# A change to a kernel

A Trainium2 kernel in Tile. Each change is traced through the code before it is run; then its result is given, and at the end why.

## The inputs

From the reference program:

~~~python
D_MODEL = 1024
BATCH = 1
SEQ = 512
DEPTH = 1
M_HEADS = 4
M_V_DIM = 128
M_QK_DIM = 64
M_CHUNK = 64
A_HEADS = 8
A_HEAD_DIM = 64
WINDOWS = (128, 512, 2048)
DILATIONS = (1, 4, 16)
ROT_DIM = A_HEAD_DIM // 4
ROPE_THETA = 500000.0
MIX_WIDTH = M_HEADS * M_V_DIM + A_HEADS * A_HEAD_DIM
IN_SPLITS = (M_HEADS * M_QK_DIM, M_HEADS * M_QK_DIM, M_HEADS * M_V_DIM, M_HEADS * M_V_DIM,
             4 * M_HEADS, A_HEADS * A_HEAD_DIM, A_HEADS * A_HEAD_DIM, A_HEADS * A_HEAD_DIM)
IN_COLS = sum(IN_SPLITS)
D_FF = 2816
N_MOD = 9
HALF_STEP = 0.5
EPS = 1e-6
NEG_INF = -1e30
DEPTH_2 = 2
RMS_EPS = 1e-6
LN_EPS = 1e-5
MIX_WIDTH_2 = D_MODEL
POOL_WIDTH = MIX_WIDTH_2 // 2
POOL_WINDOWS = (2, 4, 8, 16)
POOL_GROUPS = len(POOL_WINDOWS)
POOL_GROUP_DIM = POOL_WIDTH // POOL_GROUPS
SSM_WIDTH = MIX_WIDTH_2 - POOL_WIDTH
SSM_GROUP_DIM = 16
SSM_GROUPS = SSM_WIDTH // SSM_GROUP_DIM
SSM_STATE = 64
DT_MIN = 0.001
DT_MAX = 0.1
CONV_CHANNELS = D_MODEL
CONV_KERNEL = 31
def setup_inputs(seed=0):
    out = dict(first_inputs(seed))
    for name, value in second_inputs(seed + 1).items():
        if name != "x":
            out[name + "_2"] = value
    return out
def setup_inputs(seed=0):
    import zlib
    import numpy as np
    out = dict(_drawn_inputs(seed))
    spreads = {}
    factors = {'g_ffn1': 8.0,
     'g_mix': 7.428,
     'g_q': 8.0,
     'g_k': 8.0,
     'g_mh': 64.0,
     'g_ffn2': 8.0,
     'pool_scale_2': 3.244,
     'ssm_log_dt_2': 19.77,
     'ssm_a_re_2': 64.0,
     'ssm_a_im_2': 19.319,
     'ssm_b_re_2': 30.32,
     'ssm_b_im_2': 29.632,
     'ssm_c_re_2': 30.032,
     'ssm_c_im_2': 30.176,
     'conv_b_2': 4.371,
     'conv_ln_g_2': 2.742,
     'conv_ln_b_2': 8.0}
    for name, (base, spread) in spreads.items():
        noise = np.random.default_rng([zlib.crc32(name.encode()), seed]).standard_normal(out[name].shape)
        drawn = base * np.exp(spread * noise) if base else spread * noise
        out[name] = __import__('jax').numpy.asarray(drawn.astype(out[name].dtype))
    for name, factor in factors.items():
        out[name] = (out[name] * factor).astype(out[name].dtype)
    return out
~~~

## The kernel

This version passes the check below. Parts that the changes do not touch are left out, as marked.

~~~python
import math
from contextlib import ExitStack, contextmanager
import numpy as np
import concourse.bass as bass
import concourse.tile as tile
from concourse import mybir
F32 = mybir.dt.float32
F32R = mybir.dt.float32r
BF16 = mybir.dt.bfloat16
I32 = mybir.dt.int32
AF = mybir.ActivationFunctionType
ALU = mybir.AluOpType
AX = mybir.AxisListType
PSUM = bass.MemoryType.PSUM
P = 128
S = 512
# ... lines 17 to 32 left out
class Ctx:
# ... lines 34 to 52 left out
    def b(self, dt=F32, tag="t"):
        return (self.act if tag == "h" else self.blk).tile([P, S], dt, tag=tag, name=self.name(tag), bufs=BUFS[tag])
# ... lines 55 to 69 left out
    def xb(self, tag, bufs, dt=F32, pool=None):
        if tag == "g":
            pool = self.rings[-1]
        return (pool or self.X).tile([P, S], dt, tag=tag, name=self.name(tag), bufs=bufs)
    def xc(self, shape, name, dt=F32, pool=None):
        return (pool or self.X).tile(shape, dt, tag=name, name=name, bufs=1)
    def small(self, n, dt=F32):
        assert n <= 64
        t = self.sm.tile([P, 64], dt, tag="s", name=self.name("s"))
        return t[:, :n]
    def c(self, shape, name, dt=F32):
        return self.const.tile(shape, dt, tag=name, name=name)
    def pacc(self):
        return self.acc.tile([P, 512], F32, tag="acc", name=self.name("pa"))
    def paux(self):
        return self.aux.tile([P, 512], F32, tag="aux", name=self.name("px"))
# ... lines 86 to 89 left out
def split(g, hi, lo, src, eng=None):
# ... lines 91 to 95 left out
    hi = g.w.tile([P, S], F32R, tag="wh", name=g.name("wh"), bufs=WS)
    lo = g.w.tile([P, S], F32R, tag="wl", name=g.name("wl"), bufs=WS)
# ... lines 98 to 109 left out
def load_cols(g, w, kk, c0, cols, r0=0):
    out = []
    step = S // cols
    for k in range(0, kk, step):
        n = min(step, kk - k)
        hi, lo = load_w(g, kview(w, r0 + k * P, n, c0, cols), n, cols)
# ... lines 116 to 133 left out
class Feed:
    def __init__(self, g, w, cols, act, ahead=2):
        self.g, self.w, self.cols, self.act = g, w, list(cols), act
        self.ready = []
        self.ahead = ahead
    def load(self):
        while self.cols and len(self.ready) < self.ahead:
            self.ready.append(load_cols(self.g, self.w, len(self.act), self.cols.pop(0), P))
    def next(self):
        self.load()
        wk = self.ready.pop(0)
        p = self.g.pacc()
        gemm(self.g, p[:], wk, self.act)
        self.load()
        return p
def fm_gemm(g, w, c0, act, bank=None):
    wk = load_cols(g, w, len(act), c0, P)
    p = bank() if bank else g.pacc()
    gemm(g, p[:], wk, act)
    return p
def fm_group(g, w, cols, act, n=NB):
    ps = [g.pacc() if i < 4 else g.paux() for i in range(len(cols))]
    for k0 in range(0, n, 4):
        wks = [load_cols(g, w, min(4, n - k0), c0, P, r0=k0 * P) for c0 in cols]
# ... lines 158 to 161 left out
def halves_out(g, w, blocks, rows, r0, acts, evac):
    wks = [load_cols(g, w, rows, m * P, P, r0=r0) for m in blocks]
    ps = [g.pacc() for _ in blocks]
    for h in range(2):
        for m, p, wk in zip(blocks, ps, wks):
            s = HALF[h]
            gemm(g, p[:, s], wk, [(hi[:, s], lo[:, s]) for hi, lo in acts])
            evac(m, p, h)
def halves_in(g, wks, nrm, bank):
    ps = [bank() for _ in wks]
# ... lines 172 to 179 left out
def rsqrt_small(g, out, v, n, V=None):
    nc = g.nc
    V = V or nc.vector
    s = g.small(n)
    nc.scalar.activation(s, v, AF.Sqrt)
    r = g.small(n)
    nc.vector.reciprocal(r, s)
    q = g.small(n)
# ... lines 188 to 190 left out
class SumSq:
# ... lines 192 to 194 left out
    def add(self, t, scale=1.0, h=None):
# ... lines 196 to 198 left out
        nc.scalar.activation(q[:, s], t[:, s], AF.Square, scale=scale)
# ... lines 200 to 203 left out
    def phases(self):
        g = self.g
        p = g.paux()
# ... lines 207 to 209 left out
    def cols(self, h=None):
        g, nc = self.g, self.g.nc
        p = g.paux()
# ... lines 213 to 216 left out
def bcast_cols(g, r):
    p = g.paux()
    for i in range(r.shape[1]):
        g.nc.tensor.matmul(p[:, i * P:(i + 1) * P], lhsT=r[:, i:i + 1].to_broadcast([P, P]), rhs=g.ident[:], start=True, stop=True)
    return p
def rstd_cols(g, ss, eps=EPS, V=None):
    nc = g.nc
    n = ss.shape[1]
    v = g.small(n)
    (V or nc.vector).tensor_scalar(v, ss, 1.0 / D, eps, op0=ALU.mult, op1=ALU.add)
    r = g.small(n)
    rsqrt_small(g, r, v, n, V)
    return r
def sqrt_table(g):
    w = g.small(1)
    g.nc.scalar.activation(w, g.ones[:, :1], AF.Sqrt)
class ModNorm:
# ... lines 234 to 244 left out
    def finish(self, h):
        g, nc = self.g, self.g.nc
        s = HALF[h]
        if not self.h:
            self.h = [(g.b(F32R, "h"), g.b(F32R, "h")) for _ in range(NB)]
        R = bcast_cols(g, rstd_cols(g, self.s.cols(h)))
        a, sh = self.a(), self.sh
        with g.later(0 if h else H_LATER):
            for b in range(NB):
# ... lines 254 to 257 left out
                nc.vector.scalar_tensor_tensor(lo[:, s], t[:, s], sh[:, b:b + 1], hi[:, s].bitcast(F32), op0=ALU.add, op1=ALU.subtract)
# ... lines 259 to 275 left out
def row_cols(g, loaded, name):
    nc = g.nc
    st, out = loaded
    n = sum(k for _, k in out.values())
    p = g.paux()
    nc.tensor.transpose(p[:, :n], st[:n, :P], g.ident[:n, :n])
# ... lines 282 to 284 left out
def setup(g, ins):
# ... lines 286 to 288 left out
    w = g.small(1)
    nc.scalar.activation(w, g.ones[:, :1], AF.Silu)
    g.ident = g.c([P, P], "ident")
    nc.scalar.dma_start(g.ident[:], ins["k_ident"])
# ... lines 293 to 295 left out
    for i in range(4):
        t = g.X.tile([P, D], F32, tag="wa", name=g.name("xt"), bufs=WA)
        nc.sync.dma_start(t[:], x[i * P:(i + 1) * P, :])
        xt.append(t)
# ... lines 300 to 317 left out
def load_x(g, xt):
    nc = g.nc
    ss = g.small(4)
# ... lines 321 to 325 left out
    for b in range(NB):
        p = g.pacc() if b < 4 else g.paux()
        for i in range(4):
            nc.tensor.transpose(p[:, i * P:(i + 1) * P], xt[i][:, b * P:(b + 1) * P], g.ident[:])
        if b in (1, 3):
            nc.vector.tensor_copy(g.x[b][:], p[:])
        else:
            nc.scalar.activation(g.x[b][:], p[:], AF.Copy)
    p = bcast_cols(g, r)
    R = g.b()
    nc.scalar.activation(R[:], p[:], AF.Copy)
    return R
def pair_load(g, w, c0, k0):
    t = g.xb("g", GF)
    v = t[:].rearrange("p (k n) -> p k n", k=2)
    g.nc.sync.dma_start(v, kview(w, k0 * P, 2, c0, 256))
    return v
def ada_loads(g, ins, part):
    w = ins["w_ada"].rearrange("o d n -> (o d) n")
    sh, sc = [], []
    for k in range(0, NB, 2):
        for chunk, out in ((0, sh), (1, sc)):
            v = pair_load(g, w, chunk * D + part * 256, k)
            out += [v[:, 0, :], v[:, 1, :]]
    return sh, sc
def ada_part(g, tiles, part):
    nc = g.nc
    sh, sc = tiles
    acc = g.xb("adah", 2)[:, :256]
    p = g.paux()
    for k in range(NB):
# ... lines 357 to 359 left out
        if k == 0:
            nc.vector.tensor_scalar(acc, sc[k], s, None, op0=ALU.mult)
        else:
            nc.vector.scalar_tensor_tensor(acc, sc[k], s, acc, op0=ALU.mult, op1=ALU.add)
# ... lines 364 to 369 left out
def first_weights(g, w, k0):
    out = [[None] * 6 for _ in range(2)]
    for cols in ((0, P), (FF, FF + P), (2 * P, FF + 2 * P)):
        raw = g.xb("g", GF)
# ... lines 374 to 376 left out
        else:
            for i, c0 in enumerate(cols):
                g.nc.sync.dma_start(v(raw)[:, :, i * P:(i + 1) * P], kview(w, k0 * P, 2, c0, P))
        hi = g.w.tile([P, S], F32R, tag="wh", name=g.name("wh"), bufs=WS)
        lo = g.w.tile([P, S], F32R, tag="wl", name=g.name("wl"), bufs=WS)
        split(g, hi[:], lo[:], raw[:])
        for i, c0 in enumerate(cols):
            slot = 2 * (c0 % FF // P) + c0 // FF
# ... lines 385 to 388 left out
def ada_steps(g, ins, chunk):
# ... lines 390 to 392 left out
    def step(k):
# ... lines 394 to 405 left out
        if k == 7:
            m = g.mod[:, chunk * 8:chunk * 8 + 8]
            for i in range(2):
                p = g.paux()
                for b in range(4):
                    c = slice((4 * i + b) * P, (4 * i + b + 1) * P)
                    nc.tensor.transpose(p[:, b * P:(b + 1) * P], acc[:, c], g.ident[:])
                q = g.small(64)
                nc.vector.tensor_reduce(q, p[:].rearrange("p (b e) -> p b e", e=8), AX.X, ALU.add)
                r = g.small(16)
# ... lines 416 to 418 left out
    return [lambda k=k: step(k) for k in range(8)]
# ... lines 420 to 429 left out
def ffn(g, h, wgu, wdown, gate, side, after, cuts, rate=1, first=None, ring=0, side_later=0, nrm=None, tail=0):
# ... lines 431 to 436 left out
    def do_side(n):
        for _ in range(n):
            with g.later(side_later):
                next(side, None)
    def evac(m, p, h=None):
# ... lines 442 to 445 left out
    for f0, f1 in zip(cuts, cuts[1:]):
        gs = []
        pre = []
        if f0 == 0:
            cols = [c + mb * P for mb in range(FIRST) for c in (0, FF)]
            if nrm:
                pre = halves_in(g, [load_cols(g, wg, NB, c, P) for c in cols[:3]], nrm, g.pacc)
                h = nrm.acts()
            else:
                pre = list(first)
        for mb in range(f0, f1):
            pg, pu = (pre.pop(0) if pre else fm_gemm(g, wg, c + mb * P, h) for c in (0, FF))
            s = g.xb("s", 3)
            nc.scalar.activation(s[:], pg[:], AF.Silu)
            nc.vector.tensor_tensor(s[:], s[:], pu[:], ALU.mult)
            hi, lo = g.xb("g", ng, F32R), g.xb("g", ng, F32R)
            split(g, hi[:], lo[:], s[:])
            gs.append((hi[:], lo[:]))
# ... lines 464 to 466 left out
        for m in range(n):
            wk = load_cols(g, wd, f1 - f0, m * P, P, r0=f0 * P)
            p = g.pacc()
            gemm(g, p[:], wk, gs)
            evac(m, p)
            do_side(1)
        if n < NB:
            halves_out(g, wd, range(n, NB), f1 - f0, f0 * P, gs, evac)
# ... lines 475 to 477 left out
def part1(g, ins, extra):
# ... lines 479 to 484 left out
    R = load_x(g, xt)
    def blocks(part):
        ada_part(g, tiles, part)
        for b in range(2 * part, 2 * part + 2):
# ... lines 489 to 493 left out
            nc.vector.scalar_tensor_tensor(lo[:], t[:], sh, hi[:].bitcast(F32), op0=ALU.add, op1=ALU.subtract)
            h.append((hi[:], lo[:]))
    ps = [g.pacc() if i < 4 else g.paux() for i in range(6)]
    for part in range(4):
        with g.later(-FIRST_PRIO if part else 0):
            blocks(part)
        if len(wk) <= part:
            wk.append(first_weights(g, wg, 2 * part))
# ... lines 502 to 510 left out
    side = [lambda: rows.append(row_load(g, ins, ROWS1))]
    for ch in (2, 4, 3, 5, 7, 6, 8):
        side += ada_steps(g, ins, ch)
        if ch in extra:
            side.append(extra[ch])
        if ch == 2:
            side.append(lambda: g.cols.update(row_cols(g, rows[0], "cols1")))
    gates = []
    def gate():
        if not gates:
            gates.append(half_gate(g, "gt1", 2))
        return gates[0]
    nrm = ModNorm(g, lambda: g.a2, modvec(g, 3))
    def add(m, h):
        if m == 0:
            g.a2 = scale_cols(g, "a2", "g_mix", 4)
        nrm.add(m, h)
    ffn(g, h, ins["w_gu1"], ins["w_down1"], gate, (f() for f in side), add, (0, 11, 22), rate=2, first=ps, ring=GF, tail=TAIL1)
    return nrm
NP = 8
GM = 24
GATES_LATER = 200
# ... lines 533 to 538 stand in the diff
    a = ang.astype(np.float64)
    c, s = np.cos(a), np.sin(a)
    kc = np.concatenate([c, c], 1).reshape(4, P, 16).transpose(1, 0, 2)
    ks = np.concatenate([-s, s], 1).reshape(4, P, 16).transpose(1, 0, 2)
    return np.ascontiguousarray(kc, np.float32), np.ascontiguousarray(ks, np.float32)
MW = 896
def attn_mask():
    d = np.abs(np.arange(P)[:, None] + 384 - np.arange(MW)[None, :])
    n = (d <= 64).astype(np.int64) + ((d % 4 == 0) & (d <= 256)) + ((d % 16 == 0) & (d <= 1024))
    return np.where(n > 0, np.log(np.maximum(n, 1)), NEG).astype(np.float32)
def mix_consts():
    kc, ks = rope_consts()
    i = np.arange(P)
    tri = np.zeros((P, 2, P), np.float32)
    tri[:, 0, :] = np.where(i[:, None] > i[None, :], -NEG, 0.0)
    tri[:, 1, :] = np.where(i[:, None] < i[None, :], -NEG, 0.0)
# ... lines 555 to 558 left out
def mix_loads(g, ins, pool):
# ... lines 560 to 567 left out
    g.qkrow = {nm: xc([P, 32], nm + "row") for nm in ("g_q", "g_k")}
    g.qkcol = {nm: xc([P, 1], nm + "col") for nm in ("g_q", "g_k")}
# ... lines 570 to 575 left out
    for t in g.qkrow.values():
        nc.vector.tensor_copy(t[:], dep.to_broadcast([P, 32]))
# ... lines 578 to 589 left out
    for nm in ("g_q", "g_k"):
        v = flat(ins[nm])
        row = g.qkrow[nm]
        dma(row[:, 0:16], v[0:16][None, :].to_broadcast([P, 16]))
        dma(row[:, 16:24], v[8:16][None, :].to_broadcast([P, 8]))
        dma(row[:, 24:32], v[0:8][None, :].to_broadcast([P, 8]))
# ... lines 596 to 598 left out
def mix_tables(g, pool):
# ... lines 600 to 604 left out
    for r in (0, 64):
        nc.vector.tensor_copy(g.sel[r:r + 36, :], g.ident[:36, :36])
    g.identb = xc([P, P], "identb", BF16)
    nc.vector.tensor_copy(g.identb[:], g.ident[:])
    g.rope = {}
    rc, rs = g.rcs
    for nm, f in (("g_q", 0.125), ("g_k", 1.0)):
        row, col = g.qkrow[nm], g.qkcol[nm]
# ... lines 613 to 615 left out
        tb = lambda c: row[:, None, c:c + 16].to_broadcast([P, 4, 16])
        nc.vector.scalar_tensor_tensor(tabc[:], rc[:], f, tb(0), op0=ALU.mult, op1=ALU.mult)
        nc.vector.scalar_tensor_tensor(tabs[:], rs[:], f, tb(16), op0=ALU.mult, op1=ALU.mult)
        if f != 1.0:
            c2 = xc([P, 1], nm + "col2")
            after(g, c2[:], dep)
            nc.vector.tensor_scalar(c2[:], col[:], f, None, op0=ALU.mult)
            for o in (0, 64):
                nc.vector.memset(c2[o:o + 16, :], 1.0)
            col = c2
        g.rope[nm] = (tabc, tabs, col)
    g.gmh = g.cols["g_mh"]
def load_pair(g, w, k, cols):
    raw = g.raws.tile([P, S], F32, tag="wr", name=g.name("wr"), bufs=WR)
    hi = g.w.tile([P, S], F32R, tag="wh", name=g.name("wh"), bufs=WS)
    lo = g.w.tile([P, S], F32R, tag="wl", name=g.name("wl"), bufs=WS)
    n = S // len(cols)
    for i, c0 in enumerate(cols):
        g.nc.sync.dma_start(raw[:, i * n:(i + 1) * n], w[k * P:(k + 1) * P, c0:c0 + n])
# ... lines 635 to 637 left out
def token_major(g, w, c0, h, evac, step=None):
    nc = g.nc
    ps = [g.pacc() for _ in range(4)]
    for k in range(NB):
        hi, lo = load_w(g, kview(w, k * P, 1, c0, 512), 1, 512) if isinstance(c0, int) else load_pair(g, w, k, c0)
        hh, hl = h[k]
        if k == GATE_K:
            g.mark = lo[:36, 0, :1].bitcast(F32)
        for tb in range(4):
            ts = slice(tb * P, (tb + 1) * P)
            mm3(g, ps[tb][:], hh[:, ts], hl[:, ts], hi[:, 0, :], lo[:, 0, :], k == 0, k == NB - 1)
        if step:
            step(k)
    for tb in range(4):
        evac(tb, ps[tb])
def qk_prep(g, w, c0, h, nm, stacked):
    nc = g.nc
    tabc, tabs, col = g.rope[nm]
    q4 = [g.xb("g", GM) for _ in range(4)]
    ss = g.small(32)
    def evac(tb, p):
        sq = g.b()
        nc.scalar.activation(sq[:], p[:], AF.Square)
        nc.vector.tensor_reduce(ss[:, tb * 8:tb * 8 + 8], sq[:].rearrange("p (h e) -> p h e", e=64), AX.X, ALU.add)
        nc.scalar.activation(q4[tb][:], p[:], AF.Copy)
    token_major(g, w, c0, h, evac)
    v = g.small(32)
    nc.vector.tensor_scalar(v, ss, 1.0 / 64, EPS, op0=ALU.mult, op1=ALU.add)
    r = g.small(32)
    rsqrt_small(g, r, v, 32)
    for tb in range(4):
        a = q4[tb][:].rearrange("p (h e) -> p h e", e=64)
        nc.vector.tensor_tensor(a, a, r[:, tb * 8:tb * 8 + 8, None].to_broadcast([P, 8, 64]), ALU.mult)
        m = g.b()
        v1 = m[:, 0:128].rearrange("p (h e) -> p h e", h=8)
        v2 = m[:, 128:256].rearrange("p (h e) -> p h e", h=8)
        nc.vector.tensor_tensor(v1, a[:, :, 0:16], tabc[:, tb, None, :].to_broadcast([P, 8, 16]), ALU.mult)
        nc.vector.tensor_tensor(v2[:, :, 0:8], a[:, :, 8:16], tabs[:, tb, None, 0:8].to_broadcast([P, 8, 8]), ALU.mult)
        nc.vector.tensor_tensor(v2[:, :, 8:16], a[:, :, 0:8], tabs[:, tb, None, 8:16].to_broadcast([P, 8, 8]), ALU.mult)
        nc.vector.tensor_tensor(a[:, :, 0:16], v1, v2, ALU.add)
# ... lines 678 to 705 stand in the diff
        nc.tensor.matmul(p[:], lhsT=q[hd][:, ts], rhs=kl[:], start=False, stop=True)
        t = g.b()
        d = 2 * tb + hd % 2
        nc.vector.tensor_tensor_reduce(t[:], p[:], g.amask[:, 384 - tb * P:384 - tb * P + S], -1.0, 3e38, op0=ALU.add, op1=ALU.min, accum_out=mn[:, one])
        nc.scalar.activation(t[:], t[:], AF.Exp, scale=-1.0, bias=mn[:, one], accum_out=den[:, d:d + 1])
        sc.append(t)
    return sc
def attn_values(g, hd, sc, v, dst):
    nc = g.nc
    po = (hd % 2) * 64
    ps = slice(po, po + 64)
    pts = []
    for sb in range(4):
        p = g.paux()
        for tb in range(4):
            nc.tensor.transpose(p[:, tb * P:(tb + 1) * P], sc[tb][:, sb * P:(sb + 1) * P], g.ident[:])
        hi, lo = g.xb("p", NP, F32R), g.xb("p", NP, F32R)
        split(g, hi[:], lo[:], p[:])
        pts.append((hi, lo))
    o = g.paux()
    for sb in range(4):
        vv = v[sb][:, hd, :, :].rearrange("p a e -> p (a e)")
        for i, pt in enumerate(pts[sb]):
            nc.tensor.matmul(o[:], lhsT=vv, rhs=pt[:], start=(sb == 0 and i == 0), stop=(sb == 3 and i == 1))
    nc.scalar.activation(dst[ps, :], o[64:, :], AF.Copy)
    nc.vector.tensor_tensor(dst[ps, :], dst[ps, :], o[:64, :], ALU.add)
def attn_pair(g, den, t):
    nc = g.nc
    rd = g.small(8)
    nc.vector.reciprocal(rd, den)
    rx = g.b()
    nc.gpsimd.tensor_copy(rx[:].rearrange("p (a e) -> p a e", e=64), rd[:, :, None].to_broadcast([P, 8, 64]))
    p = g.paux()
    for tb in range(4):
        ts = slice(tb * P, (tb + 1) * P)
        nc.tensor.matmul(p[:, ts], lhsT=rx[:, ts], rhs=g.ident[:], start=True, stop=True)
    nc.vector.tensor_tensor(t[:], t[:], p[:], ALU.mult)
# ... lines 743 to 760 stand in the diff
    out = []
    for r in (slice(0, 64), slice(64, P)):
        t = g.xb("g", GM, F32R)
        f = scale if isinstance(scale, float) else scale[r, :]
        nc.scalar.activation(t[:64, :], p[r, :], AF.Copy, scale=f)
        nc.vector.scalar_tensor_tensor(t[64:, :], p[r, :], f, t[:64, :].bitcast(F32), op0=ALU.mult, op1=ALU.subtract)
        out.append(t)
    return out
def crossed_block(g, p, scale, tag="h"):
    nc = g.nc
    out = []
    for r in (slice(0, 64), slice(64, P)):
        hi, x = g.xb("g", GM, F32R), (g.b(F32R, "h") if tag == "h" else g.xb("g", GM, F32R))
        f = scale if isinstance(scale, float) else scale[r, :]
        nc.gpsimd.memset(hi[64:, :].bitcast(F32), 0.0)
        nc.scalar.activation(hi[:64, :], p[r, :], AF.Copy, scale=f)
        nc.scalar.activation(x[64:, :], p[r, :], AF.Copy, scale=f)
        nc.vector.scalar_tensor_tensor(x[:64, :], p[r, :], f, hi[:64, :].bitcast(F32), op0=ALU.mult, op1=ALU.subtract)
        out.append((hi, x))
    return out
class Gates:
    pass
def gate_weights(g, w, c0):
    nc = g.nc
    raw = g.w.tile([P, NB, 16], F32, tag="wg", name="wgr", bufs=1)
    nc.sync.dma_start(raw[:], kview(w, 0, NB, c0, 16))
# ... lines 787 to 797 left out
def mlstm_gates(g, p):
    nc = g.nc
    R = 36
    def t(nm):
        return (g.b() if nm in ("li", "lfx", "lfa", "e1", "e2", "e3", "en", "u") else g.xb("g", GM))[:R]
# ... lines 803 to 806 left out
    nc.scalar.activation(a[:], a[:], AF.Exp, scale=-1.0)
    nc.scalar.activation(a[:], a[:], AF.Ln, bias=1.0)
    nc.vector.scalar_tensor_tensor(x[:], x[:], 0.0, a[:], op0=ALU.min, op1=ALU.subtract)
    bc, u, M = t("bc"), t("u"), t("M")
# ... lines 811 to 815 left out
    nc.vector.tensor_tensor(u[:], li[:], bc[:], ALU.subtract)
    bt = g.small(4)
# ... lines 818 to 821 left out
    m = g.small(8)
# ... lines 823 to 836 left out
    nc.vector.tensor_tensor(v4(e1), u4, bt[:R, :, None].to_broadcast([R, 4, P]), ALU.add)
    nc.vector.memset(e2[:], 0.0)
    nc.vector.memset(e3[:], 0.0)
    nc.vector.tensor_tensor(v4(e2)[F_, 0:2], v4(e1)[F_, 0:2], bt[F_, 1:3, None].to_broadcast([4, 2, P]), ALU.add)
    nc.vector.tensor_tensor(v4(e2)[B_, 2:4], v4(e1)[B_, 2:4], bt[B_, 1:3, None].to_broadcast([4, 2, P]), ALU.add)
# ... lines 842 to 844 left out
    nc.scalar.activation(en[:], en[:], AF.Exp, scale=-1.0)
    m2 = g.xb("g", GM, F32R)
# ... lines 847 to 851 left out
    yield G
    ident = g.xc([R, R], "identg")
    nc.gpsimd.tensor_copy(ident[:, :1], G.gate)
    nc.gpsimd.tensor_copy(ident[:], g.ident[:R, :R])
    for half, rows in ((0, (u, e1)), (1, (e2, e3, en))):
        pc = g.paux()
        for qi, q in enumerate(rows):
            for j in range(4):
                if q is e3 and j in (1, 2):
                    continue
                i = qi * 4 + j
                nc.tensor.transpose(pc[:, i * R:(i + 1) * R], q[:, j * P:(j + 1) * P], ident[:])
# ... lines 864 to 875 left out
def mlstm_head(g, hd, G, q, k, v1, hm, ss):
    nc = g.nc
    ex = []
    for d in range(2):
        row = d * 32 + hd
        pb, pd = g.paux(), g.paux()
        for pp, last in ((pb, True), (pd, False)):
            nc.tensor.matmul(pp[:], lhsT=g.sel[:, row:row + 1].to_broadcast([P, P]), rhs=G.m[:], start=True, stop=last)
        nc.tensor.matmul(pd[:], lhsT=g.identb[:], rhs=g.tri[:, d, None, :].to_broadcast([P, 4, P]), start=False, stop=True)
        es = []
        for j in range(4):
            e = g.xb("p", NP)
            js = slice(j * P, (j + 1) * P)
            nc.scalar.activation(e[:, js], pd[:, js], AF.Exp, scale=-1.0, bias=G.c["u", j][:, row:row + 1])
            for i in (range(j + 1, 4) if d == 0 else range(j)):
                iss = slice(i * P, (i + 1) * P)
                nc.scalar.activation(e[:, iss], pb[:, iss], AF.Exp, scale=-1.0, bias=G.c[f"e{abs(i - j)}", j][:, row:row + 1])
            es.append(e)
        ex.append(es)
    yield
    qh, ql = q[hd]
    for j in range(4):
        p = g.pacc()
        js = slice(j * P, (j + 1) * P)
        nc.tensor.matmul(p[:], lhsT=k[hd][:, js], rhs=qh[:], start=True, stop=False)
        nc.tensor.matmul(p[:], lhsT=k[hd][:, js], rhs=ql[:], start=False, stop=True)
        for d, r in ((0, slice(j * P, S)), (1, slice(0, (j + 1) * P))):
            nc.vector.tensor_tensor(ex[d][j][:, r], ex[d][j][:, r], p[:, r], ALU.mult)
    for tb in range(4):
        ts = slice(tb * P, (tb + 1) * P)
        po_ = g.paux()
        o = po_[:, :258].rearrange("p (d n) -> p d n", d=2)
        for d in range(2):
            js = range(tb + 1) if d == 0 else range(tb, 4)
            for j in js:
                nc.tensor.matmul(o[:, d, :], lhsT=ex[d][j][:, ts], rhs=v1[j][:, hd, :], start=(j == js[0]), stop=(j == js[-1]))
        rd = g.small(2)
        en = G.c["en", tb][:, hd:hd + 33:32]
# ... lines 914 to 916 left out
        dst = hm[tb][:, hd * P:(hd + 1) * P]
# ... lines 918 to 920 left out
        nc.scalar.activation(sq[:, :P], dst, AF.Square, accum_out=ss[:, tb * 4 + hd:tb * 4 + hd + 1])
def mixer1(g, ins, nrm, gate, after):
    nc = g.nc
    w = ins["w_in"].rearrange("o d n -> (o d) n")
    pg, *pk = halves_in(g, [gate_weights(g, w, 1536)] + [load_cols(g, w, NB, 256 + i * P, P) for i in range(2)], nrm, g.pacc)
    h = nrm.acts()
    gates = mlstm_gates(g, pg)
    mk = [t for p in pk for t in stacked_block(g, p, 0.125)]
    mq = [t for i in range(2) for t in crossed_block(g, fm_gemm(g, w, i * P, h, g.paux), 1.0, "g")]
    with g.later(GATES_LATER):
        G = next(gates)
    v1 = [wide(g, F32)[:, :4 * 129].rearrange("p (h e) -> p h e", h=4) for _ in range(4)]
    for t in v1:
        nc.vector.memset(t[:, :, 128:129], 1.0)
    def evac_v(tb, p):
        nc.scalar.activation(v1[tb][:, :, 0:128], p[:].rearrange("p (h e) -> p h e", h=4), AF.Copy)
# ... lines 937 to 943 stand in the diff
        next(heads[i], None)
        if i < 3:
            next(heads[i + 1], None)
    next(heads[0])
    advance(0)
# ... lines 949 to 984 stand in the diff
        nc.vector.scalar_tensor_tensor(g.x[m][:, s], p[:, s], gate[:, m:m + 1], g.x[m][:, s], op0=ALU.mult, op1=ALU.add)
        after(m, h)
    for m, p in enumerate(fm_group(g, wo, [i * P for i in range(4)], act)):
        evac(m, p)
    for m in range(4, NB - TAIL2):
        evac(m, fm_gemm(g, wo, m * P, act))
    halves_out(g, wo, range(NB - TAIL2, NB), NB, 0, act, evac)
MAGIC = 12582912.0
LOG2E = 1.4426950408889634
LN2H = 0.693145751953125
LN2L = 1.428606765330187e-06
TPI = (6.28125, 0.0019350051879882812, 3.01991598196e-07)
S5_BETWEEN = ((2, 1), (5, 3, 4), (8, 6, 7), (11, 9, 10))
S5P = ''
NQ = 16
CT = 4
NCH = S // CT
def expf(g, out, z, n):
    nc = g.nc
    c, k, f, q = g.small(n), g.small(n), g.small(n), g.small(n)
# ... lines 1005 to 1015 left out
    ki = g.small(n, I32)
# ... lines 1017 to 1021 left out
def cmul(g, outr, outi, a, b, n):
    nc = g.nc
    (ar, ai), (br, bi) = a, b
    t1, t2 = g.small(n), g.small(n)
# ... lines 1026 to 1028 left out
    t3, t4 = g.small(n), g.small(n)
    V.tensor_tensor(t3, ar, bi, ALU.mult)
    V.tensor_tensor(t4, ai, br, ALU.mult)
    V.tensor_tensor(outr, t1, t2, ALU.subtract)
# ... lines 1033 to 1042 left out
def ssm_cols(g, ins, m):
# ... lines 1044 to 1048 left out
    yield
    p = g.paux()
    nc.tensor.transpose(p[:, :16], t[:16, :P], g.ident[:16, :16])
# ... lines 1052 to 1057 left out
    V.tensor_copy(rows[32:48, :P].rearrange("q (g p) -> q g p", g=2), rows[32:48, P:P + 2, None].to_broadcast([16, 2, 64]))
    p = g.paux()
    nc.tensor.transpose(p[:, :48], rows[:48, :P], g.ident[:48, :48])
# ... lines 1061 to 1063 left out
    dt = g.small(16)
    yield
    expf(g, dt, ld, 16)
    yield
    z, mag, ang = g.small(16), g.xc([P, 16], "mag", pool=m.pool), g.small(16)
# ... lines 1069 to 1071 left out
    yield
    k, r = g.small(16), g.small(16)
# ... lines 1074 to 1079 left out
    yield
    sn, sh, cs = g.small(16), g.small(16), g.small(16)
    nc.scalar.activation(sn, r, AF.Sin)
    nc.scalar.activation(sh, r, AF.Sin, scale=0.5)
# ... lines 1084 to 1095 left out
    yield
    den, kr, ki, t = g.small(16), g.xc([P, 16], "kr", pool=m.pool), g.xc([P, 16], "ki", pool=m.pool), g.small(16)
    V.tensor_tensor(den, ar, ar, ALU.mult)
    V.tensor_tensor(t, ai, ai, ALU.mult)
    V.tensor_tensor(den, den, t, ALU.add)
    V.reciprocal(den, den)
    nr = g.small(16)
# ... lines 1103 to 1106 left out
    V.tensor_tensor(kr[:], kr[:], den, ALU.mult)
    V.tensor_tensor(ki[:], a(0)[1], ar, ALU.mult)
    V.tensor_tensor(t, nr, ai, ALU.mult)
    V.tensor_tensor(ki[:], ki[:], t, ALU.subtract)
    V.tensor_tensor(ki[:], ki[:], den, ALU.mult)
    m.pr, m.pi, m.rho, m.kr, m.ki = pr, pi, rho, kr, ki
    yield
    u = [(cs, sn)]
    for _ in range(2):
        n = (g.small(16), g.small(16))
        cmul(g, *n, u[-1], u[-1], 16)
        u.append(n)
    w = u[-1]
    nrm, t2 = g.small(16), g.small(16)
# ... lines 1121 to 1124 left out
    w = (g.small(16), g.small(16))
    V.tensor_tensor(w[0], u[-1][0], nrm, ALU.mult)
    V.tensor_tensor(w[1], u[-1][1], nrm, ALU.mult)
    yield
    V = nc.vector
    tabs = []
    for lv, cnt in ((0, 16), (1, 8)):
# ... lines 1132 to 1137 left out
        while n < cnt:
            t1 = g.b()
            v = lambda i: t1[:, i * 128:i * 128 + 16 * n].rearrange("p (q c) -> p q c", q=16)
            br = w[0][:, :, None].to_broadcast([P, 16, n])
            bi = w[1][:, :, None].to_broadcast([P, 16, n])
# ... lines 1143 to 1146 left out
            V.tensor_tensor(tr[:, :, n:2 * n], v(0), v(1), ALU.subtract)
            V.tensor_tensor(ti[:, :, n:2 * n], v(2), v(3), ALU.add)
            w2 = (g.small(16), g.small(16))
# ... lines 1150 to 1152 left out
            yield
        tabs.append((tr, ti))
    (fr, fi), (cr, ci) = tabs
    m.ph = []
    for b in range(4):
        cs, sn, tm = g.xb("ph", 8, pool=m.pool), g.xb("ph", 8, pool=m.pool), g.b()
        v4 = lambda t: t[:].rearrange("p (q a c) -> p q a c", q=4, a=8)
        qs = slice(4 * b, 4 * b + 4)
        bf = lambda t: t[:, qs, None, :].to_broadcast([P, 4, 8, 16])
        bc = lambda t: t[:, qs, :, None].to_broadcast([P, 4, 8, 16])
        V.tensor_tensor(v4(cs), bf(fr), bc(cr), ALU.mult)
        V.tensor_tensor(v4(tm), bf(fi), bc(ci), ALU.mult)
        V.tensor_tensor(cs[:], cs[:], tm[:], ALU.subtract)
# ... lines 1166 to 1168 left out
        m.ph.append((cs, sn))
        yield
def ssm_bc(g, ins, m):
# ... lines 1172 to 1180 left out
    kr = m.kr[:, :, None].to_broadcast([P, 16, 16])
    ki = m.ki[:, :, None].to_broadcast([P, 16, 16])
    V.tensor_tensor(bb[:, 0], b4[:, 0], kr, ALU.mult)
    V.tensor_tensor(tv[:, 0], b4[:, 1], ki, ALU.mult)
    V.tensor_tensor(bb[:, 0], bb[:, 0], tv[:, 0], ALU.subtract)
# ... lines 1186 to 1188 left out
    yield
# ... lines 1190 to 1192 left out
    for i, nm in enumerate(("ssm_c_re_2", "ssm_c_im_2")):
        nc.scalar.dma_start(c4[:, i], ins[nm].rearrange("o (b g) h p -> (o g h) b p", b=4))
        yield
        p = g.paux()
        for b in range(4):
            nc.tensor.transpose(p[:64, b * P:(b + 1) * P], c4[:, i, b], g.ident[:])
# ... lines 1199 to 1202 left out
def blockdiag(g, dst, j, src, pw, b, conj_neg):
# ... lines 1204 to 1213 left out
    ar = pw[0][:, q, None].to_broadcast([P, 4, 16])
    ai = pw[1][:, q, None].to_broadcast([P, 4, 16])
    t = [g.small(64).rearrange("p (q h) -> p q h", q=4) for _ in range(4)]
# ... lines 1217 to 1220 left out
    for gg in range(2):
        V.tensor_tensor(dst[0][H[gg], :, j, gg, :], t[0][H[gg]], t[1][H[gg]], ALU.subtract)
        if conj_neg:
            V.scalar_tensor_tensor(dst[1][H[gg], :, j, gg, :], t[2][H[gg]], -1.0, t[3][H[gg]], op0=ALU.mult, op1=ALU.subtract)
        else:
            V.tensor_tensor(dst[1][H[gg], :, j, gg, :], t[2][H[gg]], t[3][H[gg]], ALU.add)
def ssm_block(g, b, m):
# ... lines 1228 to 1236 left out
    yield
    win = [g.xb("win", 8, pool=m.pool), g.xb("win", 8, pool=m.pool)]
    for t, w in zip(Q, win):
        p = g.paux()
        for q in range(4):
            nc.tensor.transpose(p[:, q * P:(q + 1) * P], t[:, q * P:(q + 1) * P], g.ident[:])
        V.tensor_copy(w[:], p[:])
    yield
# ... lines 1245 to 1251 left out
    p = g.paux()
# ... lines 1253 to 1255 left out
    yield
    T = g.xb("T", 4, pool=m.pool)
# ... lines 1258 to 1267 left out
    nc.gpsimd.tensor_tensor(d4, g.ident[:, None, :].to_broadcast([P, 4, P]), m.dc[:, 4 * b:4 * b + 4, None].to_broadcast([P, 4, P]), ALU.mult)
    nc.gpsimd.tensor_tensor(T[:], T[:], dd[:], ALU.add)
    yield
    O = [g.xb("O", 8, pool=m.pool), g.xb("O", 8, pool=m.pool)]
    for t in O:
        nc.gpsimd.memset(t[:], 0.0)
    for j in range(4):
        blockdiag(g, [v5(t) for t in O], j, m.ct, pw(j + 1), b, True)
        yield
    m.blocks.append((win, O, T))
def ssm_prep(g, ins, m):
    yield from ssm_cols(g, ins, m)
    yield from ssm_bc(g, ins, m)
    for b in range(4):
        yield from ssm_block(g, b, m)
def s5_flip(g, b, Z):
    U = g.xb("U", 2)
    g.nc.scalar.activation(U[:], flip_blocks(g, [Z[:, b, q, :] for q in range(4)])[:], AF.Copy)
    return U
def s5_in(g, b, U, m):
# ... lines 1288 to 1291 left out
    t = g.xb("zt", 2)
    vr, vi = g.paux(), g.paux()
# ... lines 1294 to 1297 left out
    zr, xr = (g.xb("zx", 1), g.b()) if b == 0 else (g.xb("ph", 8, pool=m.pool) for _ in range(2))
    zi = g.xb("zt", 2)
# ... lines 1300 to 1304 left out
    V.tensor_tensor(zi[:], zi[:], t[:], ALU.subtract)
    for z in (zr, zi):
        for q in range(4):
            c = slice(q * P, (q + 1) * P)
            V.tensor_tensor_scan(z[:, c], m.rho[:, 4 * b + q:4 * b + q + 1].to_broadcast([P, P]), z[:, c], 0.0, op0=ALU.mult, op1=ALU.add)
    V.tensor_tensor(xr[:], zr[:], cs[:], ALU.mult)
    V.tensor_tensor(t[:], zi[:], sn[:], ALU.mult)
    V.tensor_tensor(xr[:], xr[:], t[:], ALU.subtract)
# ... lines 1313 to 1316 left out
def s5_out(g, s, m):
    nc = g.nc
    U, xr, xi, O, T = s
    yp = g.paux()
    for q in range(4):
        c = slice(q * P, (q + 1) * P)
        c1 = slice(q * P + 1, (q + 1) * P)
        c0 = slice(q * P, (q + 1) * P - 1)
        nc.tensor.matmul(yp[:, c], lhsT=T[:, c], rhs=U[:, c], start=True, stop=False)
        nc.tensor.matmul(yp[:, c1], lhsT=O[0][:, c], rhs=xr[:, c0], start=False, stop=False)
        nc.tensor.matmul(yp[:, c1], lhsT=O[1][:, c], rhs=xi[:, c0], start=False, stop=True)
    ye, yt = g.b(), g.b()
    nc.scalar.activation(ye[:], yp[:], AF.Copy)
    p = flip_blocks(g, [ye[:, q * P:(q + 1) * P] for q in range(4)])
    nc.scalar.activation(yt[:].rearrange("p (j q h) -> p q j h", j=4, q=4), p[:].rearrange("p (q j h) -> p q j h", j=4, q=4), AF.Copy)
    p = flip_blocks(g, [yt[:, j * P:(j + 1) * P] for j in range(4)])
    hi, lo = g.xb("O", 8, F32R, pool=m.pool), g.xb("O", 8, F32R, pool=m.pool)
    split(g, hi[:], lo[:], p[:])
    return hi[:], lo[:]
def pool_block(g, i, u, pw, pos):
# ... lines 1337 to 1348 left out
    V.scalar_tensor_tensor(a[:], a[:], 1.0 / w, u[:], op0=ALU.mult, op1=ALU.subtract)
    yield
    p = g.pacc()
    nc.tensor.matmul(p[:], lhsT=pw[:, i, :], rhs=a[:], start=True, stop=True)
    y = g.xb("yp", 4)
    nc.scalar.activation(phased(y[:]), timed(p[:]), AF.Copy, scale=g.cols["pool_scale_2"][:, i:i + 1])
    yield y
# ... lines 1356 to 1359 left out
def scaled_input(g, cols, b, by_time=False):
    nc = g.nc
    hi, lo = g.b(F32R, "h"), g.b(F32R, "h")
    c = cols[:, b:b + 1]
    x = timed(g.x[b][:]) if by_time else phased(g.x[b][:])
    nc.scalar.activation(phased(hi[:]), x, AF.Copy, scale=c)
    nc.vector.scalar_tensor_tensor(phased(lo[:]), x, c, phased(hi[:].bitcast(F32)), op0=ALU.mult, op1=ALU.subtract)
    return hi[:], lo[:]
class EvenNorm:
# ... lines 1369 to 1374 left out
    def add(self, b, h=None):
        g = self.g
        self.u.append(scaled_input(g, self.ge, b, True))
        self.s1.add(g.x[b])
        self.s2.add(g.x[b], scale=g.cols["g_final"][:, b:b + 1])
# ... lines 1380 to 1393 left out
def out_blocks(g, w, act, after, tail=0):
    def evac(m, p, h=None):
# ... lines 1396 to 1404 left out
def even(g, ins, nrm, m, after):
# ... lines 1406 to 1440 left out
    U = s5_flip(g, 0, Z)
    block(0)
    st = s5_in(g, 0, U, m)
    for b in range(1, 5):
# ... lines 1445 to 1447 left out
        if b < 4:
            U = s5_flip(g, b, Z)
        block(first)
        nxt = s5_in(g, b, U, m) if b < 4 else None
# ... lines 1452 to 1459 left out
        hi, lo = (g.xb("win", 8, F32R, pool=m.pool) for _ in range(2))
# ... lines 1461 to 1469 left out
        hi, lo = g.xb("T", 4, F32R, pool=m.pool), g.xb("yp", 4, F32R)
# ... lines 1471 to 1488 left out
class PlainNorm:
# ... lines 1490 to 1497 left out
    def finish(self):
        g, nc = self.g, self.g.nc
        r = rstd_cols(g, self.s.cols())
        R = g.xc([P, S], "R6")
# ... lines 1502 to 1571 left out
def odd(g, ins, nrm, after):
# ... lines 1573 to 1595 left out
    def pair(b):
        Z = g.X.tile([P, 2, 4, P], F32, tag="Z", name=g.name("Z"), bufs=2)
        zv = Z[:].rearrange("p b q (j h) -> p (b q) j h", j=4)
        def evac(j, p):
# ... lines 1600 to 1614 left out
    def step(op, b):
# ... lines 1616 to 1647 left out
    R = bcast_cols(g, rstd_cols(g, ss.cols(), LN_EPS))
# ... lines 1649 to 1656 left out
        hi, lo = g.b(F32R, "h"), g.b(F32R, "h")
# ... lines 1658 to 1753 left out
~~~

## The check

Each version is built for the chip and then run in the instruction-level simulator with its race detector on. The run must end, and the outputs must be finite and agree with the reference within bounds. A version can fail by a data race, a semaphore race, a deadlock, NaN or inf, wrong values, a read of memory that it has not written, or a refusal by the build. The simulator fills memory that was never written with NaN and refuses most reads of bytes that still belong to an earlier tile. Tile gives a tile its slot at its first write; tiles of one tag take their slots in the order in which the code first writes them, while other ready work may be reordered; a deadlock over slots is found when the kernel is built.

## Change 1, to the kernel above

~~~diff
--- before.py
+++ after.py
@@ -533,6 +533,8 @@
 GATE_K = 3
 MH = 4
 AH = 8
+V_STEP = 1
+EARLY = 1
 def rope_consts():
     inv = (np.float32(500000.0) ** (-2.0 * np.arange(8, dtype=np.float32) / 16)).astype(np.float32)
     ang = np.arange(S, dtype=np.float32)[:, None] * inv[None, :]
@@ -678,28 +680,40 @@
     out = []
     yield out
     for b in range(4):
-        p = g.paux()
-        for tb in range(4):
-            nc.tensor.transpose(p[:, tb * P:(tb + 1) * P], q4[tb][:, b * P:(b + 1) * P], g.ident[:])
-        out += stacked_block(g, p, col) if stacked else crossed_block(g, p, col)
+        if stacked:
+            p = g.paux()
+            for tb in range(4):
+                nc.tensor.transpose(p[:, tb * P:(tb + 1) * P], q4[tb][:, b * P:(b + 1) * P], g.ident[:])
+            out += stacked_block(g, p, col)
+            continue
+        for hd in (2 * b, 2 * b + 1):
+            p = g.paux()
+            for tb in range(4):
+                twice = q4[tb][:, None, hd * 64:hd * 64 + 64].to_broadcast([P, 2, 64])
+                nc.tensor.transpose(p[:, tb * P:(tb + 1) * P], twice, g.ident[:])
+            hi, lo = g.xb("g", GM, F32R), g.xb("g", GM, F32R)
+            nc.scalar.activation(hi[:], p[:], AF.Copy, scale=col[:, :])
+            nc.vector.scalar_tensor_tensor(lo[:], p[:], col[:, :], hi[:].bitcast(F32), op0=ALU.mult, op1=ALU.subtract)
+            out.append((hi, lo))
+        yield
 def wide(g, dt):
     return g.X.tile([P, 2 * S], dt, tag="v", name=g.name("v"), bufs=4)
-def v_prep(g, w, c0, h):
+def v_prep(g, w, c0, h, step):
     nc = g.nc
     out = []
     def evac(tb, p):
         t = wide(g, F32R)[:].rearrange("p (h a e) -> p h a e", h=AH, a=2)
         split(g, t[:, :, 0, :], t[:, :, 1, :], p[:].rearrange("p (h e) -> p h e", e=64))
         out.append(t)
-    token_major(g, w, c0, h, evac)
+    token_major(g, w, c0, h, evac, step)
     return out
-def attn_scores(g, hd, q, k, den):
+def attn_scores(g, hd, q, k, den, bank):
     nc = g.nc
     kh, kl = k[hd]
     sc = []
     mn = g.small(4)
     for tb in range(4):
-        p = g.pacc()
+        p = bank()
         ts = slice(tb * P, (tb + 1) * P)
         one = slice(tb, tb + 1)
         nc.tensor.matmul(p[:], lhsT=q[hd][:, ts], rhs=kh[:], start=True, stop=False)
@@ -743,18 +757,19 @@
     hi, lo = g.b(F32R, "h"), g.b(F32R, "h")
     split(g, hi[:], lo[:], t[:])
     return hi[:], lo[:]
-def attention(g, q, k, v):
+def attention(g, q, k, v, den, early, between):
     out = []
-    den = [g.small(8) for _ in range(AH // 2)]
-    sc = attn_scores(g, 0, q, k, den[0])
+    ready = list(early)
     for hd in range(AH):
-        nxt = attn_scores(g, hd + 1, q, k, den[(hd + 1) // 2]) if hd + 1 < AH else None
+        while len(ready) <= min(hd + 1, AH - 1):
+            n = len(ready)
+            ready.append(attn_scores(g, n, q, k, den[n // 2], g.pacc))
         if hd % 2 == 0:
             o = g.xb("g", GM)
-        attn_values(g, hd, sc, v, o)
+        attn_values(g, hd, ready[hd], v, o)
         if hd % 2:
             out.append(attn_pair(g, den[hd // 2], o))
-        sc = nxt
+        between(hd)
     return out
 def stacked_block(g, p, scale):
     nc = g.nc
@@ -937,7 +952,7 @@
     token_major(g, w, 512, h, evac_v)
     G.gate = g.mark
     next(gates, None)
-    hm = [g.xb("g", GM) for _ in range(4)]
+    hm = [g.xb("hm", 4) for _ in range(4)]
     ss = g.small(16)
     heads = [mlstm_head(g, i, G, mq, mk, v1, hm, ss) for i in range(4)]
     def advance(i):
@@ -949,36 +964,42 @@
     qp = qk_prep(g, w, 1552, h, "g_q", True)
     q = next(qp)
     advance(1)
-    gs = []
-    def evac_o(tb, p):
-        s = g.xb("g", GM)
-        nc.scalar.activation(s[:], p[:], AF.Sigmoid)
-        gs.append(s)
-    token_major(g, w, 1024, h, evac_o)
+    kp = qk_prep(g, w, 2064, h, "g_k", False)
+    k = next(kp)
     next(qp, None)
     advance(2)
-    kp = qk_prep(g, w, 2064, h, "g_k", False)
-    k = next(kp)
-    advance(3)
+    v = v_prep(g, w, 2576, h, lambda i: advance(3) if i == V_STEP else None)
     vv, r = g.small(16), g.small(16)
     nc.vector.tensor_scalar(vv, ss, 1.0 / P, EPS, op0=ALU.mult, op1=ALU.add)
     rsqrt_small(g, r, vv, 16)
-    for tb in range(4):
+    def evac_o(tb, p):
+        s = g.b()
+        nc.scalar.activation(s[:], p[:], AF.Sigmoid)
         for hd in range(4):
             c = slice(hd * P, (hd + 1) * P)
-            nc.vector.scalar_tensor_tensor(hm[tb][:, c], hm[tb][:, c], r[:, tb * 4 + hd:tb * 4 + hd + 1], gs[tb][:, c], op0=ALU.mult, op1=ALU.mult)
-    v = v_prep(g, w, 2576, h)
-    next(kp, None)
-    act = []
-    for b in range(4):
-        p = g.paux()
-        for tb in range(4):
-            nc.tensor.transpose(p[:, tb * P:(tb + 1) * P], hm[tb][:, b * P:(b + 1) * P], g.ident[:])
-        hi, lo = g.b(F32R, "h"), g.b(F32R, "h")
-        nc.scalar.activation(hi[:], p[:], AF.Copy, scale=g.gmh[:, b:b + 1])
-        nc.vector.scalar_tensor_tensor(lo[:], p[:], g.gmh[:, b:b + 1], hi[:].bitcast(F32), op0=ALU.mult, op1=ALU.subtract)
-        act.append((hi[:], lo[:]))
-    act += attention(g, q, k, v)
+            nc.vector.scalar_tensor_tensor(hm[tb][:, c], hm[tb][:, c], r[:, tb * 4 + hd:tb * 4 + hd + 1], s[:, c], op0=ALU.mult, op1=ALU.mult)
+    den = [g.small(8) for _ in range(AH // 2)]
+    early = []
+    def during_o(i):
+        next(kp, None)
+        if i >= 4 and len(early) < EARLY:
+            early.append(attn_scores(g, len(early), q, k, den[0], g.paux))
+    token_major(g, w, 1024, h, evac_o, during_o)
+    def memory():
+        act = []
+        for b in range(4):
+            p = g.paux()
+            for tb in range(4):
+                nc.tensor.transpose(p[:, tb * P:(tb + 1) * P], hm[tb][:, b * P:(b + 1) * P], g.ident[:])
+            hi, lo = g.b(F32R, "h"), g.b(F32R, "h")
+            nc.scalar.activation(hi[:], p[:], AF.Copy, scale=g.gmh[:, b:b + 1])
+            nc.vector.scalar_tensor_tensor(lo[:], p[:], g.gmh[:, b:b + 1], hi[:].bitcast(F32), op0=ALU.mult, op1=ALU.subtract)
+            act.append((hi[:], lo[:]))
+            yield act
+    mem = memory()
+    act = [None]
+    rest = attention(g, q, k, v, den, early, lambda hd: act.__setitem__(0, next(mem)) if hd >= AH - 4 else None)
+    act = act[0] + rest
     wo = ins["w_out"].rearrange("o d n -> (o d) n")
     def evac(m, p, h=None):
         s = HALF[h]
~~~

### Trace

1. Hunks in order.
 - Constants `V_STEP = 1` and `EARLY = 1` are added.
 - `qk_prep`: the non-stacked branch builds k per head from a doubled transpose. It takes one `paux` bank and two `"g"` tiles per head, and yields after each b.
 - `v_prep` takes a `step` and passes it to `token_major`. `attn_scores` takes a `bank`.
 - `attention` takes `den`, `early` and `between`, and keeps scores in `ready`.
 - `hm` moves from tag `"g"` to tag `"hm"` with 4 slots.
 - `mixer1`: the order becomes q, k, v, o. `advance(3)` moves inside v's `token_major`. The o gate is applied in `evac_o` from a `g.b()` tile. k blocks and the early scores run inside o's `token_major`. The memory transposes become a generator driven by `between`.

2. New k values. Is the score still the product? q is stacked: rows 0–63 hold q_hi, rows 64–127 hold q_lo. Now `hi` holds k_hi in both halves and `lo` holds k_lo in both. The first matmul gives q_hi·k_hi + q_lo·k_hi, and the second adds q_hi·k_lo + q_lo·k_lo. That is the full product. Column `hd * 64` of `q4[tb]` is the old column b·128 plus r, with hd = 2b or 2b+1. `col` was read before on rows 0–63 and 64–127, so `col[:, :]` is written on all 128 rows. The values close.

3. Operands of that branch. `twice` is [128, 2, 64] with a zero step, 128 columns, read from SBUF by TensorE. Its partitions come from dim 0 only. The output `p[:, tb * P:(tb + 1) * P]` is 128 by 128 fp32, and four of them fill one 2 KiB bank. The vector instruction reads one PSUM tensor (`p`) plus SBUF `hi` and a column; the Trainium skill's PSUM page allows at most one PSUM tensor input on VectorE. This is legal as printed.

4. Generator trips. For q, `continue` skips the yield, so `next(qp, None)` emits all 8 tiles. For k, the first `next(kp)` yields the list. In o's `token_major`, i=0..3 emit b=0..3 and i=4 ends the generator. At i=4, `early` is empty, so head 0's scores are emitted; k then has 16 tiles in 8 pairs. At i=5..7, `len(early) < EARLY` is false. `k[0]` exists before it is read.

5. `"g"` slots, GM = 24. Do q and k overfill them? While k is built, q holds 8 and `q4` of k holds 4. After heads 0–5, k holds 12, which makes 24. `hi` of head 6 would be the 25th. It waits for `q4`, whose last reads are head 7's transposes. Those need only another `paux` bank, not a `"g"` slot, so they can go ahead. Four slots then free, for exactly the four tiles left. Later `o` takes what head 0's scores release: one q tile and two k tiles. This closes if `aux` has a second bank, which the passing `pb, pd = g.paux(), g.paux()` already requires.

6. `hm` in its own tag: four tiles are asked for and each is written by the heads before `evac_o` reads it. `r` is computed after `advance(3)` is emitted, so `ss` has all 16 columns. The 8 KiB per partition of added room cannot be summed from the printed lines.

7. `memory()` and `between`: it is called at hd=4..7, so four times, and each yields `act`. `act[0]` then has 4 entries and `rest` adds 4, which matches the order of rows in `w_out`. `den` is made before `during_o` is called. Closed.

8. Now `advance(3)` inside v's `token_major`. Can it run while v's product is open? `ps = [g.pacc() for _ in range(4)]` takes four `"acc"` tiles, first written at k=0 by `mm3` for tb=0..3. They are released only after `evac(tb, ps[tb])`, which follows k=7. At k=1 the step calls `advance(3)`, which resumes head 3 past its `yield`. The first lines there are `p = g.pacc()` and the two matmuls with `k[hd]`. This is the fifth `"acc"` tile, first written after v's four.

9. By itself that wait could end: v's k=2..7 matmuls do not depend on head 3, so the evacuation could free the banks. The evacuation's destination decides. `evac` in `v_prep` writes `wide(g, F32R)`, tag `"v"`, and `wide` has `bufs=4`. The mLSTM values `v1 = [wide(g, F32)... for _ in range(4)]` hold all four slots of that tag.

10. When are the `v1` slots released? Head 3 reads `rhs=v1[j][:, hd, :]`. Direction d=0 at tb=3 reads j=0..3, and d=1 at tb=0 reads j=0..3. So no `v1` tile is free before head 3's value matmuls. Those read `ex[d][j]` after the multiply by `p`, which is the `g.pacc()` tile of step 8.

11. The cycle: v's evacuation of `ps[0]` waits for a `"v"` slot; that slot waits for head 3's last value matmuls; they wait for head 3's `p` in `"acc"`; that waits for a v bank, released only by v's evacuation. In the old order `advance(3)` was emitted before `v_prep`, so head 3's four `p` tiles came before v's four in the tag and no cycle existed. Moving ready work does not help, because first writes within one tag keep code order.

12. The cycle needs `"acc"` to have four banks; a fifth would let head 3 cycle through it one j at a time. The pool's size stands in lines left out. PSUM has 8 banks per the Trainium skill's PSUM page. The printed idiom `g.pacc() if i < 4 else g.paux()` recurs in `fm_group`, `load_x` and `part1`, which fits four accumulators. The diff also gives the early scores `g.paux` while `token_major` is open, which fits a full `"acc"`. `part1` holds two `aux` banks while `ada_part` takes another, so `aux` has at least three and `acc` at most five.

13. The remaining place, `"t"` tiles: the early scores hold four while `evac_o` takes one at a time, and attention holds eight as it did before with `sc` and `nxt`. No further wait arises there.

14. Weighing: the k algebra, the `"g"` ring and the generators close. The slot cycle between `"acc"` and `"v"` in v's `token_major` holds on every schedule with four `acc` banks, and it would be met at the build. The forecast is a deadlock, with the unseen pool size as the remaining doubt.

Verdict before the run: it deadlocks (chance of passing: 14 in 100).

### Result

The version was refused by the build.

~~~text
AssertionError: matmul: the stationary operand (lhsT) lowers to [[512, 128], [0, 2], [1, 64]], which must be a [K, M] pattern with exactly one free dimension (got 3 dims including the partition dim); slice or rearrange lhsT so its free dims merge (the compiler back end: "RHS AP can only have one free dimension")
  line 987, in mixer1: token_major(g, w, 1024, h, evac_o, during_o)
  line 652, in token_major: step(k)
  line 984, in during_o: next(kp, None)
  line 693, in qk_prep: nc.tensor.transpose(p[:, tb * P:(tb + 1) * P], twice, g.ident[:])
~~~

## Trying a fix

The build refuses `twice` as stationary operand of `nc.tensor.transpose`: `[[512, 128], [0, 2], [1, 64]]` has two free dimensions, and the zero step cannot merge with the 64-column run. The change's line `twice = ...to_broadcast([P, 2, 64])` sets this off, at the first `next(kp, None)` of `during_o`. The doubled columns must stand contiguously in SBUF before the transpose; a copy into a `g.b()` tile keeps the one full-width transpose and evacuation per head. The build stopped while emitting, before slots were settled, so the cycle of steps 8 to 11 was never tested. Head 3's `p` likely waits there for v's `"acc"` banks, whose evacuation needs the `"v"` slots that head 3 still reads. Taking head 3's products from `paux` cuts it and keeps `advance(3)` inside v.

~~~diff
--- before.py
+++ after.py
@@ -689,7 +689,10 @@
         for hd in (2 * b, 2 * b + 1):
             p = g.paux()
+            dup = g.b()
             for tb in range(4):
+                ts = slice(tb * P, (tb + 1) * P)
                 twice = q4[tb][:, None, hd * 64:hd * 64 + 64].to_broadcast([P, 2, 64])
-                nc.tensor.transpose(p[:, tb * P:(tb + 1) * P], twice, g.ident[:])
+                nc.gpsimd.tensor_copy(dup[:, ts].rearrange("p (a e) -> p a e", e=64), twice)
+                nc.tensor.transpose(p[:, ts], dup[:, ts], g.ident[:])
             hi, lo = g.xb("g", GM, F32R), g.xb("g", GM, F32R)
             nc.scalar.activation(hi[:], p[:], AF.Copy, scale=col[:, :])
@@ -911,5 +914,5 @@
     qh, ql = q[hd]
     for j in range(4):
-        p = g.pacc()
+        p = g.paux() if hd == MH - 1 else g.pacc()
         js = slice(j * P, (j + 1) * P)
         nc.tensor.matmul(p[:], lhsT=k[hd][:, js], rhs=qh[:], start=True, stop=False)
~~~

Each transpose now reads 128 contiguous columns, and the copy has the broadcast form that `attn_pair` already uses. `dup` is one `"t"` tile per head, released by its transposes before the early scores need four. The last `"g"` tiles still wait only for `q4`, now freed by head 7's copies. Head 3 needs no v bank, so the `"v"` slots come free. What remains is unseen pool sizes and the SBUF room of the new `"hm"` tag; passing is more likely than not. Chance of passing: 71 in 100.

The patched version passed the check.

The run confirms the patched version as a whole, simulated and not run on a chip. The `dup` copy cures the refused operand. The `paux` hunk guesses at the left-out pool sizes and is unproven alone; it spends `aux` banks on head 3's products. "must stand contiguously" is too strong: one free dimension suffices. `attn_pair` broadcasts the last axis, `rd[:, :, None]`; the copy broadcasts a middle one.

## Why change 1 failed

By the message, a stationary operand needs exactly one free dimension. Two free dimensions merge, with an inner step of 1, where the outer step equals the inner extent. Before the change each block transposed the plain slice `q4[tb][:, b * P:(b + 1) * P]`, which takes two neighbouring heads as one run of 128 columns, so the rule was met without a copy. The q pass still does so.

On a chip. The build refuses this version, so no program exists and nothing reaches a chip.

The trace in hindsight. Step 3 went wrong. It called `twice` "[128, 2, 64] with a zero step, 128 columns, read from SBUF by TensorE" and passed it after checking partitions, bank size and the VectorE inputs. It assumed that 128 columns in any free pattern will do for a stationary operand. Other printed operands pointed the other way: `r[:, i:i + 1].to_broadcast([P, P])` is a broadcast `lhsT` with a single free dimension, while the three-dimensional broadcast of `g.tri` is given as `rhs`.

Steps 8 to 12 forecast a cycle between `"acc"` and `"v"`. The refusal came first, while instructions were being traced, so no run tested that cycle. It depends on the size of the `acc` pool. The patched version keeps `advance(3)` inside v's product but takes head 3's `p` from `paux`, so its pass does not settle whether the cycle was there.

To carry over. When a change hands a broadcast or rearranged view to a matmul or transpose, write out its [step, count] list and check that the stationary operand's free dims merge into one, as the message requires. A correct column count does not show this.
